# Two-layer encoder with feed-forward blocks, differential attention and gated convolution

A Trainium2 kernel in raw Bass, and a series of changes to it. Each change is traced through the code, then its result is given.

The kernel keeps the activations `x` in SBUF and runs `DEPTH` = 2 layers, each a feed-forward block, a mixing block with differential attention and gated convolution, and a second feed-forward block. The sync engine streams weight stages into two slots of `raw`; the scalar engine makes the rounded high part `wh`, the vector engine the remainder `wl`, and the tensor engine adds three products per tile in PSUM. Norm statistics over `D` come from squares (scalar engine), all but the last of them summed into `acc` (gpsimd), reduced by matmuls against `ones`, turned into an inverse root by `rsqrt` on the vector engine, and spread over all partitions by a matmul with `diag`. The engines are ordered by counting semaphores, most of whose thresholds are computed from the layer, pair and stage indices, and dependent vector instructions by `drain`. `RAW_CREDIT` and `READ_CREDIT` are increments given at the start, so that waits for "slot free" and "bank free" pass the first time.

## The inputs

The reference program's inputs, by name, type and shape:

~~~text
x: float32 [1, 512, 1024]
w_in: float32 [2, 1024, 8192]
b_gate: float32 [2, 2048]
conv_w: float32 [2, 3, 1024]
w_conv_out: float32 [2, 1024, 1024]
w_attn_out: float32 [2, 1024, 1024]
lam_vec: float32 [2, 4, 64]
subln_w: float32 [2, 128]
w_o: float32 [2, 1024, 1024]
ffn1_w13: float32 [2, 1024, 5632]
ffn1_w2: float32 [2, 2816, 1024]
ffn2_w13: float32 [2, 1024, 5632]
ffn2_w2: float32 [2, 2816, 1024]
norm_w: float32 [2, 6, 1024]
~~~

## The kernel

This version passes the check below.

~~~python
import math
import numpy as np
import concourse.bass as bass
from concourse import mybir
from contextlib import ExitStack
DEPTH = 2
D = 1024
T = 512
DFF = 2816
HEADS = 8
P = 128
KT = D // P
FT = DFF // P
UP = FT // 2
TT = T // P
HD = 64
EPS = 1e-6
SCALE = HD ** -0.5
STAGE = 2048
FFN = 2 * UP + UP
PAIRS = HEADS // 2
ATT = 6
MIX = ATT * PAIRS + 4 * 4 + 4
STAGES = 2 * FFN + MIX
M0 = FFN
GC0 = M0 + ATT * PAIRS
CO0 = GC0 + 4
AO0 = CO0 + 4
GA0 = AO0 + 4
WO0 = GA0 + 4
F20 = M0 + MIX
WIDE = 2 * 2 * UP + ATT * PAIRS + 8
RAW_CREDIT = 2
READ_CREDIT = 1
def encoder_kernel(nc, xT, w_in, w_conv_out, w_attn_out, w_o, ffn1_w13, ffn1_w2, ffn2_w13, ffn2_w2,
                   norm_wT, b_gateT, conv_wT, sublnT, lam_vec, ropeC, ropeS, ident_in, lam_const, out):
    f32, f32r, i32 = mybir.dt.float32, mybir.dt.float32r, mybir.dt.int32
    ALU, ACT, AX = mybir.AluOpType, mybir.ActivationFunctionType, mybir.AxisListType
    ds = bass.ds
    with ExitStack() as ctx:
        def sb(name, shape, dt=f32):
            return ctx.enter_context(nc.sbuf_tensor(name, shape, dt))
        def sem(name):
            return ctx.enter_context(nc.semaphore(name))
        x = sb("x", [P, KT, T])
        xh = sb("xh", [P, KT, T], f32r)
        xl = sb("xl", [P, KT, T], f32r)
        yw = sb("yw", [P, KT, T])
        hid = sb("hid", [P, FT, T])
        raw = sb("raw", [P, 2, STAGE])
        wh = sb("wh", [P, 2, STAGE], f32r)
        wl = sb("wl", [P, 2, STAGE], f32r)
        jit = sb("jit", [P, 2, 2, 2, T], f32r)
        aT = jit[:, :, :, :, :].rearrange("p a b c t -> p a (b c) t")
        qh = sb("qh", [P, T], f32r)
        ql = sb("ql", [P, T], f32r)
        kh = sb("kh", [P, 2, T], f32r)
        kl = sb("kl", [P, 2, T], f32r)
        vh = sb("vh", [P, TT, P], f32r)
        vl = sb("vl", [P, TT, P], f32r)
        cosT = sb("cosT", [P, T])
        sinT = sb("sinT", [P, T])
        rpre = sb("rpre", [P, T])
        acc = sb("acc", [P, T])
        sq = sb("sq", [P, 2, T])
        diag = sb("diag", [P, TT, P])
        ones = sb("ones", [P, P])
        ident = sb("ident", [P, P])
        nw = sb("nw", [P, DEPTH, 6, KT])
        bg = sb("bg", [P, DEPTH, 2, KT])
        cw = sb("cw", [P, DEPTH, 3, KT])
        sub = sb("sub", [P, DEPTH])
        lamc = sb("lamc", [P, 2, DEPTH])
        nlam = sb("nlam", [P, DEPTH])
        lsum = sb("lsum", [P, 2 * DEPTH])
        lexp = sb("lexp", [P, 2 * DEPTH])
        rv = sb("rv", [P, TT])
        rt = sb("rt", [P, TT])
        ry = sb("ry", [P, TT])
        mx = sb("mx", [P, 2])
        nmx = sb("nmx", [P, 2, 2])
        psums = sb("psums", [P, 2, 2])
        rsum = sb("rsum", [P, 2])
        c1 = sb("c1", [P, 2])
        gz, th, uz = yw[:, 0:2, :], yw[:, 2:4, :], yw[:, 4:6, :]
        zq, zk, zv = yw[:, 0:2, :], yw[:, 2:4, :], yw[:, 4:6, :]
        pm = yw[:, 6:8, :]
        convb = hid[:, 19:21, :]
        att = hid[:, 16:18, :]
        shuf = hid[:, 18, :]
        cu = hid[:, 21, :]
        gatez = hid[:, 16:18, :]
        gateth = hid[:, 18:20, :]
        lamv = hid[:, 0, 0:DEPTH * 4 * HD]
        PS = ctx.enter_context(nc.psum_tensor("PS", [P, 8, T], f32))
        SC, TR, OB = 4, 6, 7
        consts_in, x_in, y_out = sem("consts_in"), sem("x_in"), sem("y_out")
        cleared, params = sem("cleared"), sem("params")
        lam_sum, lam_exp = sem("lam_sum"), sem("lam_exp")
        w_loaded = [sem("w_loaded0"), sem("w_loaded1")]
        w_hi, w_lo, w_used = sem("w_hi"), sem("w_lo"), sem("w_used")
        x_ready, x_hi, xw_ready = sem("x_ready"), sem("x_hi"), sem("xw_ready")
        sq_ready, acc_done = sem("sq_ready"), sem("acc_done")
        stat, diag_ready, wide, r_ready = sem("stat"), sem("diag_ready"), sem("wide"), sem("r_ready")
        wide_read = sem("wide_read")
        gz_ready, th_ready, h_ready = sem("gz_ready"), sem("th_ready"), sem("h_ready")
        y_ready = sem("y_ready")
        y_scaled, co_read, ao_read = sem("y_scaled"), sem("co_read"), sem("ao_read")
        z_ready, q_hi, qk_lo = sem("z_ready"), sem("q_hi"), sem("qk_lo")
        v_tr, v_hi, v_lo = sem("v_tr"), sem("v_hi"), sem("v_lo")
        s_ready, s_max, s_exp = sem("s_ready"), sem("s_max"), sem("s_exp")
        c_ready, p_scaled, a_ready = sem("c_ready"), sem("p_scaled"), sem("a_ready")
        a_tr, a_hi, a_lo = sem("a_tr"), sem("a_hi"), sem("a_lo")
        pv, o_sq, o_stat, o_diag, o_wide, o_done = (sem("pv"), sem("o_sq"), sem("o_stat"), sem("o_diag"),
                                                    sem("o_wide"), sem("o_done"))
        conv_done = sem("conv_done")
        gate_z, gate_th, m_ready = sem("gate_z"), sem("gate_th"), sem("m_ready")
        N_CONST = 10
        block = ctx.enter_context(nc.Block())
        @block.sync
        def _(sp):
            for k in range(KT):
                sp.dma_start(x[:, k, :], xT[k * P:(k + 1) * P, :]).then_inc(x_in, 16)
            def load(L, s, slot, src):
                sp.wait_ge(w_lo, L * STAGES + s + (RAW_CREDIT - 1))
                sp.dma_start(raw[:, slot, :].rearrange("p (k c) -> p k c", c=src.shape[-1]), src) \
                    .then_inc(w_loaded[slot], 16)
            def wide_src(w, L, col):
                return w[L, :, ds(col, 256)].rearrange("(k p) c -> p k c", p=P)
            def deep_src(w, L, row):
                return w[L, ds(row, 2 * P), :].rearrange("(k p) c -> p k c", p=P)
            def ffn(L, s0, w13, w2):
                a = s0 % 2
                with sp.Fori(0, UP) as i:
                    load(L, s0 + i * 2, a, wide_src(w13, L, i * 256))
                    load(L, s0 + i * 2 + 1, 1 - a, wide_src(w13, L, i * 256 + DFF))
                s1 = s0 + 2 * UP
                with sp.Fori(0, UP // 2) as i:
                    load(L, s1 + i * 2, a, deep_src(w2, L, i * 4 * P))
                    load(L, s1 + i * 2 + 1, 1 - a, deep_src(w2, L, i * 4 * P + 2 * P))
                load(L, s1 + UP - 1, a, deep_src(w2, L, (UP - 1) * 2 * P))
            def four(L, s0, src):
                for n in range(4):
                    load(L, s0 + n, (s0 + n) % 2, src(n))
            with sp.Fori(0, DEPTH) as L:
                ffn(L, 0, ffn1_w13, ffn1_w2)
                with sp.Fori(0, PAIRS) as i:
                    for n, first in enumerate((3 * D, 4 * D, 5 * D, 0, D, 2 * D)):
                        load(L, M0 + i * ATT + n, (M0 + n) % 2, wide_src(w_in, L, i * 256 + first))
                four(L, GC0, lambda n: wide_src(w_in, L, 6 * D + n * 256))
                four(L, CO0, lambda n: deep_src(w_conv_out, L, n * 2 * P))
                four(L, AO0, lambda n: deep_src(w_attn_out, L, n * 2 * P))
                four(L, GA0, lambda n: wide_src(w_in, L, 7 * D + n * 256))
                four(L, WO0, lambda n: deep_src(w_o, L, n * 2 * P))
                ffn(L, F20, ffn2_w13, ffn2_w2)
            for k in range(KT):
                sp.wait_ge(x_ready, DEPTH * 3 * KT - KT + k + 1)
                sp.dma_start(out[k * P:(k + 1) * P, :], x[:, k, :]).then_inc(y_out, 16)
            sp.wait_ge(y_out, 16 * KT)
        @block.gpsimd
        def _(pool):
            pool.memset(ones[:, :], 1.0).then_inc(cleared, 1)
            for t in (kh, kl):
                pool.memset(t[:, :, :].bitcast(f32), 0.0).then_inc(cleared, 1)
            def sums(L, n):
                for k in range(1, KT - 1):
                    pool.wait_ge(sq_ready, L * (6 * KT) + n * KT + k + 1)
                    if k > 1:
                        pool.wait_ge(acc_done, L * 36 + n * 6 + k - 1)
                    pool.tensor_tensor(acc[:, :], acc[:, :], sq[:, k % 2, :], ALU.add).then_inc(acc_done, 1)
            with pool.Fori(0, DEPTH) as L:
                with pool.Fori(0, 6) as n:
                    sums(L, n)
        @block.scalar
        def _(act):
            for dst, src in ((nw, norm_wT), (bg, b_gateT), (cw, conv_wT), (sub, sublnT), (lamc, lam_const),
                             (cosT, ropeC), (sinT, ropeS), (ident, ident_in)):
                flat = dst[:, :] if len(dst.shape) == 2 else dst[:].rearrange(
                    "p a b -> p (a b)" if len(dst.shape) == 3 else "p a b c -> p (a b c)")
                act.dma_start(flat, src[:, :]).then_inc(consts_in, 16)
            act.dma_start(lamv, lam_vec.rearrange("l a d -> (l a d)").partition_broadcast(P)).then_inc(consts_in, 16)
            def split(L, s, slot, src=None, ready=(), first=False):
                act.wait_ge(w_loaded[slot], L * (8 * STAGES) + s * 8 + (16 - 8 * slot))
                if not first:
                    act.wait_ge(w_used, L * STAGES + s - 1)
                for q, v in ready:
                    act.wait_ge(q, v)
                if src is not None:
                    act.activation(jit[:, slot, 0, :, :], src, ACT.Copy)
                act.activation(wh[:, slot, :], raw[:, slot, :], ACT.Copy).then_inc(w_hi, 1)
            def square(L, n, k, src):
                if k >= 3:
                    act.wait_ge(acc_done, L * 36 + n * 6 + k - 2)
                act.activation(acc[:, :] if k == 0 else sq[:, k % 2, :], src, ACT.Square).then_inc(sq_ready, 1)
            def pre(L, n):
                for k in range(KT):
                    act.wait_ge(x_ready, L * (3 * KT) + ((n - 1) * KT + k + 1 if n else 0))
                    act.activation(xh[:, k, :], x[:, k, :], ACT.Copy, scale=nw[:, ds(L, 1), 2 * n, k]).then_inc(x_hi, 1)
                    square(L, 2 * n, k, x[:, k, :])
            def rms(L, n):
                act.wait_ge(wide, L * 6 + 2 * n + 1)
                act.activation(rpre[:, :], PS[:, 5, :], ACT.Copy).then_inc(r_ready, 1)
            def post(L, n):
                y0 = (0, 3 * KT, 4 * KT)[n]
                for m in range(KT):
                    act.wait_ge(y_ready, L * (5 * KT) + y0 + m + 1)
                    square(L, 2 * n + 1, m, PS[:, m, :])
                    act.activation(yw[:, m, :], PS[:, m, :], ACT.Copy, scale=nw[:, ds(L, 1), 2 * n + 1, m]) \
                       .then_inc(y_scaled, 1)
            def ffn(L, w, s0, n):
                a = s0 % 2
                G = (L * 2 + w) * UP
                pre(L, n)
                def step(i, s, last, first=False):
                    def up_src(ii):
                        return hid[:, ds(ii * 2, 2), :]
                    split(L, s + 2, a, None if not last else up_src(0), [(h_ready, G + 1)] if last else ())
                    if first:
                        rms(L, n)
                    act.wait_ge(gz_ready, G + i + 1)
                    act.activation(th, gz, ACT.Tanh, scale=0.5).then_inc(th_ready, 1)
                    split(L, s + 3, 1 - a, None if not last else up_src(1), [(h_ready, G + 2)] if last else ())
                step(0, s0, False, first=True)
                with act.Fori(1, UP - 1) as i:
                    step(i, s0 + i * 2, False)
                step(UP - 1, s0 + 2 * (UP - 1), True)
                s1 = s0 + 2 * UP
                with act.Fori(0, (UP - 3) // 2) as i:
                    split(L, s1 + i * 2 + 2, a, hid[:, ds(i * 4 + 4, 2), :], [(h_ready, G + i * 2 + 3)])
                    split(L, s1 + i * 2 + 3, 1 - a, hid[:, ds(i * 4 + 6, 2), :], [(h_ready, G + i * 2 + 4)])
                split(L, s1 + UP - 1, a, hid[:, FT - 2:FT, :], [(h_ready, G + UP)])
            act.wait_ge(lam_sum, 1)
            act.activation(lexp[:, :], lsum[:, :], ACT.Exp).then_inc(lam_exp, 1)
            act.wait_ge(x_in, 16 * KT)
            act.wait_ge(params, 1)
            act.wait_ge(cleared, 3)
            with act.Fori(0, DEPTH) as L:
                split(L, 0, 0, first=True)
                split(L, 1, 1, first=True)
                ffn(L, 0, 0, 0)
                split(L, M0, 1)
                post(L, 0)
                split(L, M0 + 1, 0)
                pre(L, 1)
                rms(L, 1)
                with act.Fori(0, PAIRS) as i:
                    A = L * PAIRS + i
                    s = M0 + i * ATT
                    def qk(hh):
                        act.wait_ge(z_ready, A * 3 + 2)
                        if hh:
                            act.wait_ge(s_ready, A * 8 + 4)
                        act.activation(qh[:, :], zq[:, hh, :], ACT.Copy)
                        act.activation(kh[0:HD, 0, :], zk[0:HD, hh, :], ACT.Copy)
                        act.activation(kh[HD:P, 1, :], zk[HD:P, hh, :], ACT.Copy).then_inc(q_hi, 1)
                    def softmax(j):
                        act.wait_ge(s_max, A * 8 + j + 1)
                        for c in range(2):
                            act.activation(pm[:, c, :], PS[:, SC + c, :], ACT.Exp, bias=nmx[:, j % 2, c:c + 1], scale=SCALE,
                                           accum_out=psums[:, j % 2, c:c + 1]).then_inc(s_exp, 1)
                        act.wait_ge(c_ready, A * 8 + j + 1)
                        act.activation(pm[:, 1, :], pm[:, 1, :], ACT.Copy, scale=c1[:, 1:2]).then_inc(p_scaled, 1)
                    def a_evac(j):
                        act.wait_ge(a_tr, A * 8 + j + 1)
                        if j % 4 == 0:
                            act.wait_ge(pv, A * 2 + j // 4)
                        act.activation(aT[:, 0, :, (j % 4) * P:(j % 4 + 1) * P],
                                       PS[:, TR, :].rearrange("p (k q) -> p k q", q=P), ACT.Copy).then_inc(a_hi, 1)
                    def v_evac(hh):
                        act.wait_ge(v_tr, A * 2 + hh + 1)
                        act.activation(vh[:, :, :], PS[:, TR, :].rearrange("p (k q) -> p k q", q=P), ACT.Copy).then_inc(v_hi, 1)
                    def o_evac(hh):
                        act.wait_ge(pv, A * 2 + hh + 1)
                        act.activation(sq[:, hh, :], PS[:, OB, :], ACT.Square)
                        act.activation(hid[:, ds(i * 2 + 8 + hh, 1), :], PS[:, OB, :].unsqueeze(1), ACT.Copy).then_inc(o_sq, 1)
                    split(L, s + 2, 1)
                    split(L, s + 3, 0)
                    split(L, s + 4, 1)
                    qk(0)
                    softmax(0)
                    v_evac(0)
                    softmax(1)
                    a_evac(0)
                    softmax(2)
                    a_evac(1)
                    softmax(3)
                    split(L, s + 5, 0)
                    qk(1)
                    a_evac(2)
                    softmax(4)
                    a_evac(3)
                    softmax(5)
                    o_evac(0)
                    a_evac(4)
                    softmax(6)
                    split(L, s + 6, 1)
                    v_evac(1)
                    a_evac(5)
                    softmax(7)
                    a_evac(6)
                    a_evac(7)
                    o_evac(1)
                    split(L, s + 7, 0)
                def gate(n, g, t, dst):
                    act.wait_ge(gate_z, L * 8 + 4 * g + t + 1)
                    for j in range(2):
                        ins = act.activation(dst[:, j, :], gatez[:, j, :], ACT.Tanh, scale=0.5,
                                             bias=bg[:, ds(L, 1), g, 2 * t + j])
                    ins.then_inc(gate_th, 1)
                for t in range(4):
                    if t < 2:
                        split(L, GC0 + t + 2, (GC0 + t) % 2)
                    else:
                        split(L, GC0 + t + 2, (GC0 + t) % 2, hid[:, 2 * t - 4:2 * t - 2, :], [(conv_done, L * PAIRS + t - 1)])
                    gate(GC0, 0, t, yw[:, 2 * t:2 * t + 2, :])
                for t in range(4):
                    if t < 2:
                        split(L, CO0 + t + 2, (CO0 + t) % 2, hid[:, 2 * t + 4:2 * t + 6, :], [(conv_done, L * PAIRS + t + 3)])
                    else:
                        split(L, CO0 + t + 2, (CO0 + t) % 2, hid[:, 2 * t + 4:2 * t + 6, :], [(o_done, L * HEADS + 2 * t - 2)])
                for t in range(2):
                    split(L, AO0 + t + 2, (AO0 + t) % 2, hid[:, 2 * t + 12:2 * t + 14, :], [(o_done, L * HEADS + 2 * t + 6)])
                split(L, AO0 + 4, AO0 % 2)
                for m in range(KT):
                    act.wait_ge(y_ready, L * (5 * KT) + 2 * KT + m + 1)
                    act.activation(hid[:, 8 + m, :], PS[:, m, :], ACT.Copy, scale=0.5).then_inc(ao_read, 1)
                split(L, AO0 + 5, (AO0 + 1) % 2)
                for t in range(4):
                    if t < 2:
                        split(L, GA0 + t + 2, (GA0 + t) % 2)
                    else:
                        split(L, GA0 + t + 2, (GA0 + t) % 2, hid[:, 2 * t - 4:2 * t - 2, :], [(m_ready, L * 4 + t - 1)])
                    gate(GA0, 1, t, gateth)
                for t in range(3):
                    if t < 2:
                        split(L, WO0 + t + 2, (WO0 + t) % 2, hid[:, 2 * t + 4:2 * t + 6, :], [(m_ready, L * 4 + t + 3)])
                    else:
                        split(L, F20, F20 % 2)
                post(L, 1)
                split(L, F20 + 1, (F20 + 1) % 2)
                ffn(L, 1, F20, 2)
                post(L, 2)
        @block.tensor
        def _(pe):
            pe.wait_ge(consts_in, 16 * 9)
            pe.wait_ge(cleared, 3)
            def product(bank, slot, off, xhi, xlo, start, stop):
                hi, lo = wh[:, slot, off:off + P], wl[:, slot, off:off + P]
                pe.matmul(PS[:, bank, :], hi, xhi, start=start, stop=False)
                pe.matmul(PS[:, bank, :], hi, xlo, start=False, stop=False)
                return pe.matmul(PS[:, bank, :], lo, xhi, start=False, stop=stop)
            def wide_ops(L, s, slot, ordinal, banks, norm=None):
                def step(k, j):
                    def run():
                        if k == 0 and j == 0:
                            pe.wait_ge(w_lo, L * STAGES + s + (RAW_CREDIT + 1))
                            pe.wait_ge(wide_read, L * WIDE + ordinal + (READ_CREDIT - 1))
                        if norm is not None and j == 0:
                            pe.wait_ge(xw_ready, L * (3 * KT) + norm * KT + k + 1)
                        mm = product(banks + j, slot, k * 256 + j * P, xh[:, k, :], xl[:, k, :], k == 0, k == KT - 1)
                        if k == KT - 1 and j == 1:
                            mm.then_inc(w_used, 1)
                    return run
                return [step(k, j) for k in range(KT) for j in range(2)]
            def wide_stage(*a, **kw):
                for op in wide_ops(*a, **kw):
                    op()
            def norm_stat(L, n):
                pe.wait_ge(acc_done, L * 36 + n * 6 + 6)
                pe.wait_ge(sq_ready, L * (6 * KT) + n * KT + KT)
                for t in range(TT):
                    pe.matmul(PS[:, 4, t:t + 1], acc[:, t * P:(t + 1) * P], ones[:, 0:1], start=True, stop=False)
                    mm = pe.matmul(PS[:, 4, t:t + 1], sq[:, 1, t * P:(t + 1) * P], ones[:, 0:1], start=False, stop=True)
                mm.then_inc(stat, 1)
            def norm_wide(L, n):
                pe.wait_ge(diag_ready, L * 6 + n + 1)
                pe.matmul(PS[:, 5, :], ones[:, :], diag[:, :, :], start=True, stop=True).then_inc(wide, 1)
            def deep_stage(L, s, slot, first, last, bank_free=None, y=None):
                pe.wait_ge(w_lo, L * STAGES + s + (RAW_CREDIT + 1))
                for m in (list(range(KT)) if last or bank_free is None else [4, 5, 6, 7, 0, 1, 2, 3]):
                    if bank_free is not None:
                        bank_free(m)
                    for kk in range(2):
                        mm = product(m, slot, kk * D + m * P, jit[:, slot, 0, kk, :], jit[:, slot, 1, kk, :],
                                     first and kk == 0, last and kk == 1)
                    if last:
                        mm.then_inc(y_ready, 1)
                if last:
                    pe.drain()
                    pe.sem_inc(w_used, 1)
                else:
                    mm.then_inc(w_used, 1)
            def ffn(L, s0, ordinal, n):
                a = s0 % 2
                wide_stage(L, s0, a, ordinal, 0, norm=n)
                norm_stat(L, 2 * n)
                wide_stage(L, s0 + 1, 1 - a, ordinal + 1, 2)
                norm_wide(L, 2 * n)
                with pe.Fori(1, UP) as i:
                    wide_stage(L, s0 + i * 2, a, ordinal + i * 2, 0)
                    wide_stage(L, s0 + i * 2 + 1, 1 - a, ordinal + i * 2 + 1, 2)
                s1 = s0 + 2 * UP
                def free(m):
                    if m == 0:
                        pe.wait_ge(wide_read, L * WIDE + ordinal + 2 * UP + READ_CREDIT)
                deep_stage(L, s1, a, True, False, free)
                with pe.Fori(0, (UP - 3) // 2 + 0) as i:
                    deep_stage(L, s1 + i * 2 + 1, 1 - a, False, False)
                    deep_stage(L, s1 + i * 2 + 2, a, False, False)
                deep_stage(L, s1 + UP - 2, 1 - a, False, False)
                deep_stage(L, s1 + UP - 1, a, False, True)
                norm_stat(L, 2 * n + 1)
                norm_wide(L, 2 * n + 1)
            with pe.Fori(0, DEPTH) as L:
                ffn(L, 0, 0, 0)
                norm_stat(L, 2)
                norm_wide(L, 2)
                o0 = 2 * UP
                with pe.Fori(0, PAIRS) as i:
                    A = L * PAIRS + i
                    ops = [wide_ops(L, M0 + i * ATT + n, (M0 + n) % 2, o0 + i * ATT + n, 2 * (n % 2), norm=1 if n == 0 else None) for n in range(ATT)]
                    for n in range(3):
                        for op in ops[n]:
                            op()
                    flow = ops[3] + ops[4] + ops[5]
                    def stage_work(n):
                        for _ in range(n):
                            flow.pop(0)()
                    def scores(j):
                        hh, qt = j // 4, j % 4
                        if qt == 0:
                            pe.wait_ge(qk_lo, A * 2 + hh + 1)
                        pe.wait_ge(s_exp, A * 16 + 2 * j)
                        q = slice(qt * P, (qt + 1) * P)
                        for c in range(2):
                            pe.matmul(PS[:, SC + c, :], qh[:, q], kh[:, c, :], start=True, stop=False)
                            pe.matmul(PS[:, SC + c, :], qh[:, q], kl[:, c, :], start=False, stop=False)
                            mm = pe.matmul(PS[:, SC + c, :], ql[:, q], kh[:, c, :], start=False, stop=True)
                        mm.then_inc(s_ready, 1)
                    def a_transpose(j):
                        pe.wait_ge(a_ready, A * 8 + j + 1)
                        pe.wait_ge(a_lo, A * 8 + j)
                        pe.wait_ge(v_lo, A * 2 + (1 if j < 5 else 2))
                        for kt in range(TT):
                            mm = pe.transpose(PS[:, TR, kt * P:(kt + 1) * P], att[:, j % 2, kt * P:(kt + 1) * P], ident[:, :])
                        mm.then_inc(a_tr, 1)
                    def v_transpose(hh):
                        pe.wait_ge(z_ready, A * 3 + 3)
                        pe.wait_ge(a_lo, A * 8 + (5 if hh else 0))
                        for kt in range(TT):
                            mm = pe.transpose(PS[:, TR, kt * P:(kt + 1) * P], zv[:, hh, kt * P:(kt + 1) * P], ident[:, :])
                        mm.then_inc(v_tr, 1)
                    def values(hh):
                        pe.wait_ge(a_lo, A * 8 + 4 * hh + 4)
                        pe.wait_ge(v_lo, A * 2 + hh + 1)
                        pe.wait_ge(o_done, A * 2 + hh)
                        for kt in range(TT):
                            pe.matmul(PS[:, OB, :], vh[:, kt, :], aT[:, 0, kt, :], start=(kt == 0), stop=False)
                            pe.matmul(PS[:, OB, :], vh[:, kt, :], aT[:, 1, kt, :], start=False, stop=False)
                            mm = pe.matmul(PS[:, OB, :], vl[:, kt, :], aT[:, 0, kt, :], start=False, stop=(kt == TT - 1))
                        mm.then_inc(pv, 1)
                    def out_stat(hh):
                        pe.wait_ge(o_sq, A * 2 + hh + 1)
                        for t in range(TT):
                            mm = pe.matmul(PS[:, OB, t:t + 1], sq[:, hh, t * P:(t + 1) * P], ones[:, 0:1], start=True, stop=True)
                        mm.then_inc(o_stat, 1)
                    def out_wide(hh):
                        pe.wait_ge(o_diag, A * 2 + hh + 1)
                        pe.matmul(PS[:, OB, :], ones[:, :], diag[:, :, :], start=True, stop=True).then_inc(o_wide, 1)
                    scores(0)
                    stage_work(5)
                    v_transpose(0)
                    scores(1)
                    stage_work(5)
                    a_transpose(0)
                    scores(2)
                    stage_work(5)
                    a_transpose(1)
                    scores(3)
                    stage_work(5)
                    a_transpose(2)
                    scores(4)
                    stage_work(5)
                    a_transpose(3)
                    scores(5)
                    stage_work(5)
                    values(0)
                    a_transpose(4)
                    scores(6)
                    stage_work(3)
                    v_transpose(1)
                    stage_work(2)
                    out_stat(0)
                    a_transpose(5)
                    scores(7)
                    stage_work(4)
                    out_wide(0)
                    a_transpose(6)
                    stage_work(2)
                    a_transpose(7)
                    stage_work(2)
                    values(1)
                    stage_work(2)
                    out_stat(1)
                    stage_work(3)
                    out_wide(1)
                o1 = o0 + ATT * PAIRS
                for t in range(4):
                    wide_stage(L, GC0 + t, (GC0 + t) % 2, o1 + t, 2 * (t % 2))
                for t in range(4):
                    def gates_read(m):
                        if m == 0:
                            pe.wait_ge(wide_read, L * WIDE + o1 + 4 + READ_CREDIT)
                        if m == 4:
                            pe.wait_ge(o_done, L * HEADS + HEADS)
                    deep_stage(L, CO0 + t, (CO0 + t) % 2, t == 0, t == 3, gates_read if t == 0 else None)
                for t in range(4):
                    def conv_read(m):
                        pe.wait_ge(co_read, L * KT + (m + 1 if m < 4 else 8))
                    deep_stage(L, AO0 + t, (AO0 + t) % 2, t == 0, t == 3, conv_read if t == 0 else None)
                pe.wait_ge(ao_read, L * KT + KT)
                for t in range(4):
                    wide_stage(L, GA0 + t, (GA0 + t) % 2, o1 + 4 + t, 2 * (t % 2))
                for t in range(4):
                    def gates_read2(m):
                        if m == 0:
                            pe.wait_ge(wide_read, L * WIDE + o1 + 8 + READ_CREDIT)
                    deep_stage(L, WO0 + t, (WO0 + t) % 2, t == 0, t == 3, gates_read2 if t == 0 else None)
                norm_stat(L, 3)
                norm_wide(L, 3)
                ffn(L, F20, o1 + 8, 2)
        @block.vector
        def _(dve):
            for _ in range(RAW_CREDIT):
                dve.memset(rv[:, :], 0.0).then_inc(w_lo, 1)
                dve.drain()
            for _ in range(READ_CREDIT):
                dve.memset(rv[:, :], 0.0).then_inc(wide_read, 1)
            dve.wait_ge(consts_in, 16 * 9)
            for n in (1, 5):
                dve.tensor_scalar(nw[:, :, n, :], nw[:, :, n, :], 0.5, None, ALU.mult)
            dve.tensor_scalar(bg[:, :, :, :], bg[:, :, :, :], 0.5, None, ALU.mult)
            dve.tensor_tensor(sub[:, :], sub[:, :], lamc[:, 1, :], ALU.mult)
            lv = lamv.rearrange("p (l a b d) -> p (l a) b d", l=DEPTH, a=2, b=2)
            prod = hid[:, 1, 0:DEPTH * 2 * HD].rearrange("p (l d) -> p l d", d=HD)
            dve.tensor_tensor(prod, lv[:, :, 0, :], lv[:, :, 1, :], ALU.mult)
            dve.drain()
            dve.tensor_reduce(lsum[:, :], prod, AX.X, ALU.add).then_inc(lam_sum, 1)
            dve.wait_ge(lam_exp, 1)
            le = lexp[:, :].rearrange("p (l a) -> p l a", a=2)
            dve.tensor_tensor(nlam[:, :], le[:, :, 1], le[:, :, 0], ALU.subtract)
            dve.drain()
            dve.tensor_tensor(nlam[:, :], nlam[:, :], lamc[:, 0, :], ALU.subtract).then_inc(params, 1)
            dve.drain()
            def rsqrt(bank_cols, count, done):
                dve.tensor_scalar(rv[:, :], bank_cols, 1.0 / count, EPS, ALU.mult, ALU.add)
                dve.drain()
                dve.tensor_scalar(rt[:, :].bitcast(i32), rv[:, :].bitcast(i32), 1, None, ALU.logical_shift_right)
                dve.drain()
                dve.tensor_scalar(ry[:, :].bitcast(i32), rt[:, :].bitcast(i32), -1.0, float(0x5F3759DF), ALU.mult, ALU.add)
                for _ in range(3):
                    dve.drain()
                    dve.tensor_tensor(rt[:, :], ry[:, :], ry[:, :], ALU.mult)
                    dve.drain()
                    dve.scalar_tensor_tensor(out=rt[:, :], in0=rt[:, :], scalar=-0.5, in1=rv[:, :], op0=ALU.mult, op1=ALU.mult)
                    dve.drain()
                    dve.scalar_tensor_tensor(out=ry[:, :], in0=rt[:, :], scalar=1.5, in1=ry[:, :], op0=ALU.add, op1=ALU.mult)
                dve.drain()
                dve.tensor_tensor(diag[:, :, :], ident[:, :].unsqueeze(1).to_broadcast([P, TT, P]),
                                  ry[:, :].unsqueeze(2).to_broadcast([P, TT, P]), ALU.mult).then_inc(done, 1)
                dve.drain()
            def split(L, s, slot, src=None):
                dve.wait_ge(w_hi, L * STAGES + s + 1)
                if src is not None:
                    dve.tensor_tensor(jit[:, slot, 1, :, :], src, jit[:, slot, 0, :, :].bitcast(f32), ALU.subtract)
                dve.tensor_tensor(wl[:, slot, :], raw[:, slot, :], wh[:, slot, :].bitcast(f32), ALU.subtract).then_inc(w_lo, 1)
            def pre(L, n):
                for k in range(KT):
                    dve.wait_ge(x_hi, L * (3 * KT) + n * KT + k + 1)
                    dve.scalar_tensor_tensor(out=xl[:, k, :], in0=x[:, k, :], scalar=nw[:, ds(L, 1), 2 * n, k],
                                             in1=xh[:, k, :].bitcast(f32), op0=ALU.mult, op1=ALU.subtract).then_inc(xw_ready, 1)
                dve.wait_ge(stat, L * 6 + 2 * n + 1)
                rsqrt(PS[:, 4, 0:TT], D, diag_ready)
            def post(L, n):
                dve.wait_ge(stat, L * 6 + 2 * n + 2)
                rsqrt(PS[:, 4, 0:TT], D, diag_ready)
                dve.wait_ge(wide, L * 6 + 2 * n + 2)
                dve.wait_ge(y_scaled, L * (3 * KT) + n * KT + KT)
                for k in range(KT):
                    dve.tensor_tensor(yw[:, k, :], PS[:, 5, :], yw[:, k, :], ALU.mult)
                    dve.drain()
                    dve.tensor_tensor(x[:, k, :], x[:, k, :], yw[:, k, :], ALU.add).then_inc(x_ready, 1)
            def rows(t):
                return t.unsqueeze(1).to_broadcast([P, 2, T])
            def scaled(dst, bank, done):
                dve.tensor_tensor(dst, PS[:, bank:bank + 2, :], rows(rpre[:, :]), ALU.mult).then_inc(done, 1)
            def used(L, s):
                dve.wait_ge(w_used, L * STAGES + s + 1)
            def ffn(L, w, s0, n):
                a = s0 % 2
                G = (L * 2 + w) * UP
                pre(L, n)
                def step(i, s, last):
                    split(L, s + 2, a, hid[:, 0:2, :] if last else None)
                    used(L, s)
                    dve.wait_ge(r_ready, L * 3 + n + 1)
                    scaled(gz, 0, wide_read)
                    dve.drain()
                    dve.sem_inc(gz_ready, 1)
                    split(L, s + 3, 1 - a, hid[:, 2:4, :] if last else None)
                    used(L, s + 1)
                    scaled(uz, 2, wide_read)
                    dve.wait_ge(th_ready, G + i + 1)
                    dve.scalar_tensor_tensor(out=gz, in0=th, scalar=1.0, in1=gz, op0=ALU.add, op1=ALU.mult)
                    dve.drain()
                    dve.scalar_tensor_tensor(out=hid[:, ds(i * 2, 2), :], in0=gz, scalar=0.5, in1=uz,
                                             op0=ALU.mult, op1=ALU.mult).then_inc(h_ready, 1)
                    dve.drain()
                with dve.Fori(0, UP - 1) as i:
                    step(i, s0 + i * 2, False)
                step(UP - 1, s0 + 2 * (UP - 1), True)
                s1 = s0 + 2 * UP
                with dve.Fori(0, (UP - 3) // 2) as i:
                    split(L, s1 + i * 2 + 2, a, hid[:, ds(i * 4 + 4, 2), :])
                    split(L, s1 + i * 2 + 3, 1 - a, hid[:, ds(i * 4 + 6, 2), :])
                split(L, s1 + UP - 1, a, hid[:, FT - 2:FT, :])
            with dve.Fori(0, DEPTH) as L:
                split(L, 0, 0)
                split(L, 1, 1)
                ffn(L, 0, 0, 0)
                split(L, M0, 1)
                post(L, 0)
                split(L, M0 + 1, 0)
                pre(L, 1)
                with dve.Fori(0, PAIRS) as i:
                    A = L * PAIRS + i
                    s = M0 + i * ATT
                    def rope(z, bank):
                        scaled(z, bank, wide_read)
                        dve.drain()
                        for hh in range(2):
                            dve.stream_shuffle(shuf, z[:, hh, :], list(range(8, 16)) + list(range(8)) + list(range(16, 32)))
                            dve.drain()
                            dve.tensor_tensor(shuf, shuf, sinT[:, :], ALU.mult)
                            dve.tensor_tensor(z[:, hh, :], z[:, hh, :], cosT[:, :], ALU.mult)
                            dve.drain()
                            ins = dve.tensor_tensor(z[:, hh, :], z[:, hh, :], shuf, ALU.add)
                            if hh == 0:
                                dve.drain()
                        ins.then_inc(z_ready, 1)
                    def qk(hh):
                        dve.wait_ge(q_hi, A * 2 + hh + 1)
                        dve.tensor_tensor(ql[:, :], zq[:, hh, :], qh[:, :].bitcast(f32), ALU.subtract)
                        dve.tensor_tensor(kl[0:HD, 0, :], zk[0:HD, hh, :], kh[0:HD, 0, :].bitcast(f32), ALU.subtract)
                        dve.tensor_tensor(kl[HD:P, 1, :], zk[HD:P, hh, :], kh[HD:P, 1, :].bitcast(f32), ALU.subtract) \
                           .then_inc(qk_lo, 1)
                    def row_max(j):
                        dve.wait_ge(s_ready, A * 8 + j + 1)
                        dve.tensor_reduce(mx[:, :], PS[:, SC:SC + 2, :], AX.X, ALU.max)
                        dve.drain()
                        dve.tensor_scalar(nmx[:, j % 2, :], mx[:, :], -SCALE, None, ALU.mult).then_inc(s_max, 1)
                    def combine(j):
                        dve.wait_ge(s_exp, A * 16 + 2 * j + 2)
                        dve.reciprocal(rsum[:, :], psums[:, j % 2, :])
                        dve.drain()
                        dve.tensor_scalar(c1[:, 1:2], rsum[:, 1:2], nlam[:, ds(L, 1)], None, ALU.mult).then_inc(c_ready, 1)
                        dve.wait_ge(p_scaled, A * 8 + j + 1)
                        if j >= 2:
                            dve.wait_ge(a_tr, A * 8 + j - 1)
                        dve.scalar_tensor_tensor(out=att[:, j % 2, :], in0=pm[:, 0, :], scalar=rsum[:, 0:1], in1=pm[:, 1, :],
                                                 op0=ALU.mult, op1=ALU.add).then_inc(a_ready, 1)
                    def a_evac(j):
                        dve.wait_ge(a_hi, A * 8 + j + 1)
                        sl = slice((j % 4) * P, (j % 4 + 1) * P)
                        dve.tensor_tensor(aT[:, 1, :, sl], PS[:, TR, :].rearrange("p (k q) -> p k q", q=P),
                                          aT[:, 0, :, sl].bitcast(f32), ALU.subtract).then_inc(a_lo, 1)
                    def v_evac(hh):
                        dve.wait_ge(v_hi, A * 2 + hh + 1)
                        dve.tensor_tensor(vl[:, :, :], PS[:, TR, :].rearrange("p (k q) -> p k q", q=P),
                                          vh[:, :, :].bitcast(f32), ALU.subtract).then_inc(v_lo, 1)
                    def out_norm(hh):
                        dve.wait_ge(o_stat, A * 2 + hh + 1)
                        rsqrt(PS[:, OB, 0:TT], P, o_diag)
                    def out_scale(hh):
                        dve.wait_ge(o_wide, A * 2 + hh + 1)
                        o = hid[:, ds(i * 2 + 8 + hh, 1), :]
                        dve.scalar_tensor_tensor(out=o, in0=o, scalar=sub[:, ds(L, 1)], in1=PS[:, OB, :].unsqueeze(1),
                                                 op0=ALU.mult, op1=ALU.mult).then_inc(o_done, 1)
                    def conv(hh):
                        yc = hid[:, ds(i * 2 + hh, 1), :].rearrange("p a t -> p (a t)")
                        w3 = [cw[:, ds(L, 1), n, ds(i * 2 + hh, 1)] for n in range(3)]
                        ins = dve.tensor_tensor(cu, PS[:, 2 + hh, :], rpre[:, :], ALU.mult)
                        if hh:
                            ins.then_inc(wide_read, 1)
                        dve.drain()
                        dve.tensor_tensor(cu, cu, yc, ALU.mult)
                        dve.drain()
                        dve.tensor_scalar(yc, cu, w3[1], None, ALU.mult)
                        dve.drain()
                        dve.scalar_tensor_tensor(out=yc[:, 1:T], in0=cu[:, 0:T - 1], scalar=w3[0], in1=yc[:, 1:T],
                                                 op0=ALU.mult, op1=ALU.add)
                        dve.drain()
                        dve.scalar_tensor_tensor(out=yc[:, 0:T - 1], in0=cu[:, 1:T], scalar=w3[2], in1=yc[:, 0:T - 1],
                                                 op0=ALU.mult, op1=ALU.add)
                        dve.drain()
                        return dve.tensor_tensor(yc, yc, convb[:, hh, :], ALU.mult)
                    dve.wait_ge(r_ready, L * 3 + 2)
                    used(L, s)
                    rope(zq, 0)
                    split(L, s + 2, 1)
                    used(L, s + 1)
                    rope(zk, 2)
                    split(L, s + 3, 0)
                    used(L, s + 2)
                    scaled(zv, 0, wide_read)
                    dve.drain()
                    dve.sem_inc(z_ready, 1)
                    split(L, s + 4, 1)
                    qk(0)
                    row_max(0)
                    combine(0)
                    v_evac(0)
                    row_max(1)
                    combine(1)
                    a_evac(0)
                    row_max(2)
                    combine(2)
                    a_evac(1)
                    row_max(3)
                    combine(3)
                    used(L, s + 3)
                    scaled(convb, 2, wide_read)
                    split(L, s + 5, 0)
                    qk(1)
                    a_evac(2)
                    row_max(4)
                    combine(4)
                    a_evac(3)
                    row_max(5)
                    combine(5)
                    a_evac(4)
                    row_max(6)
                    combine(6)
                    used(L, s + 4)
                    scaled(hid[:, ds(i * 2, 2), :], 0, wide_read)
                    split(L, s + 6, 1)
                    v_evac(1)
                    out_norm(0)
                    a_evac(5)
                    row_max(7)
                    combine(7)
                    out_scale(0)
                    a_evac(6)
                    a_evac(7)
                    out_norm(1)
                    used(L, s + 5)
                    conv(0)
                    dve.drain()
                    conv(1).then_inc(conv_done, 1)
                    out_scale(1)
                    split(L, s + 7, 0)
                    dve.drain()
                for t in range(4):
                    if t < 2:
                        split(L, GC0 + t + 2, (GC0 + t) % 2)
                    else:
                        split(L, GC0 + t + 2, (GC0 + t) % 2, hid[:, 2 * t - 4:2 * t - 2, :])
                    used(L, GC0 + t)
                    dve.wait_ge(gate_th, L * 8 + t)
                    scaled(gatez, 2 * (t % 2), wide_read)
                    dve.drain()
                    dve.sem_inc(gate_z, 1)
                for t in range(3):
                    split(L, CO0 + t + 2, (CO0 + t) % 2, hid[:, 2 * t + 4:2 * t + 6, :])
                dve.wait_ge(gate_th, L * 8 + 4)
                for m in range(KT):
                    dve.wait_ge(y_ready, L * (5 * KT) + KT + m + 1)
                    dve.scalar_tensor_tensor(out=hid[:, m, :], in0=yw[:, m, :], scalar=1.0, in1=PS[:, m, :],
                                             op0=ALU.add, op1=ALU.mult).then_inc(co_read, 1)
                split(L, CO0 + 5, (CO0 + 3) % 2, hid[:, 10:12, :])
                for t in range(4):
                    if t < 2:
                        split(L, AO0 + t + 2, (AO0 + t) % 2, hid[:, 2 * t + 12:2 * t + 14, :])
                    else:
                        split(L, AO0 + t + 2, (AO0 + t) % 2)
                dve.wait_ge(ao_read, L * KT + KT)
                for t in range(4):
                    if t < 2:
                        split(L, GA0 + t + 2, (GA0 + t) % 2)
                    else:
                        split(L, GA0 + t + 2, (GA0 + t) % 2, hid[:, 2 * t - 4:2 * t - 2, :])
                    used(L, GA0 + t)
                    scaled(gatez, 2 * (t % 2), wide_read)
                    dve.drain()
                    dve.sem_inc(gate_z, 1)
                    dve.wait_ge(gate_th, L * 8 + 5 + t)
                    dve.scalar_tensor_tensor(out=gateth, in0=gateth, scalar=1.0, in1=hid[:, 8 + 2 * t:10 + 2 * t, :],
                                             op0=ALU.add, op1=ALU.mult)
                    dve.drain()
                    dve.scalar_tensor_tensor(out=hid[:, 2 * t:2 * t + 2, :], in0=hid[:, 2 * t:2 * t + 2, :], scalar=0.5,
                                             in1=gateth, op0=ALU.mult, op1=ALU.add).then_inc(m_ready, 1)
                    dve.drain()
                for t in range(3):
                    if t < 2:
                        split(L, WO0 + t + 2, (WO0 + t) % 2, hid[:, 2 * t + 4:2 * t + 6, :])
                    else:
                        split(L, F20, F20 % 2)
                post(L, 1)
                split(L, F20 + 1, (F20 + 1) % 2)
                ffn(L, 1, F20, 2)
                post(L, 2)
def rope_tables():
    rot = HD // 4
    half = rot // 2
    inv = (np.float32(500000.0) ** (-np.arange(0, rot, 2, dtype=np.float32) / np.float32(rot))).astype(np.float32)
    ang = np.arange(T, dtype=np.float32)[None, :] * inv[:, None]
    cos, sin = np.cos(ang).astype(np.float32), np.sin(ang).astype(np.float32)
    C, S = np.ones((P, T), np.float32), np.zeros((P, T), np.float32)
    for base in (0, HD):
        C[base:base + half], C[base + half:base + rot] = cos, cos
        S[base:base + half], S[base + half:base + rot] = -sin, sin
    return C, S
def kernel(**inputs):
    import concourse.bacc as _bacc
    from concourse.bass_utils import run_bass_kernel_spmd as _run
    a = {k: np.asarray(v) for k, v in inputs.items()}
    C, S = rope_tables()
    init = [0.8 - 0.6 * math.exp(-0.3 * l) for l in range(DEPTH)]
    lam_const = np.broadcast_to(np.array(init + [1.0 - v for v in init], np.float32), (P, 2 * DEPTH))
    def columns(v):
        return v.reshape(-1, P).T
    arrays = {
        "xT": a["x"][0].T, "w_in": a["w_in"], "w_conv_out": a["w_conv_out"], "w_attn_out": a["w_attn_out"],
        "w_o": a["w_o"], "ffn1_w13": a["ffn1_w13"], "ffn1_w2": a["ffn1_w2"], "ffn2_w13": a["ffn2_w13"],
        "ffn2_w2": a["ffn2_w2"], "norm_wT": columns(a["norm_w"]), "b_gateT": columns(a["b_gate"]),
        "conv_wT": columns(a["conv_w"]), "sublnT": columns(a["subln_w"]), "lam_vec": a["lam_vec"],
        "ropeC": C, "ropeS": S, "ident_in": np.eye(P, dtype=np.float32), "lam_const": lam_const,
    }
    arrays = {f"in_{k}": np.ascontiguousarray(v) for k, v in arrays.items()}
    nc = _bacc.Bacc("TRN2", target_bir_lowering=False, num_devices=1)
    args = [nc.dram_tensor(k, v.shape, mybir.dt.from_np(v.dtype), kind="ExternalInput").ap() for k, v in arrays.items()]
    out = nc.dram_tensor("out_0", (D, T), mybir.dt.float32, kind="ExternalOutput").ap()
    encoder_kernel(nc, *args, out)
    r = _run(nc, [arrays], core_ids=[0])
    return np.ascontiguousarray(r.results[0]["out_0"].T)[None]
~~~

## The check

Each version is built for the chip and then run in the instruction-level simulator with its race detector on. The run must end, and the outputs must be finite and agree with the reference within bounds. A version can fail by a data race (a PSUM bank conflict among them), a semaphore race, a deadlock, NaN or inf, wrong values, a read of memory that it has not written, or a refusal by the build. The simulator fills memory that was never written with NaN and refuses most reads of bytes that still belong to an earlier tile.

## Change 1, to the kernel above

~~~diff
--- before.py
+++ after.py
@@ -233,7 +233,6 @@
             act.activation(lexp[:, :], lsum[:, :], ACT.Exp).then_inc(lam_exp, 1)
             act.wait_ge(x_in, 16 * KT)
             act.wait_ge(params, 1)
-            act.wait_ge(cleared, 3)
             with act.Fori(0, DEPTH) as L:
                 split(L, 0, 0, first=True)
                 split(L, 1, 1, first=True)
~~~

The change removes the scalar engine's `act.wait_ge(cleared, 3)`, which stood before its loop over layers, and leaves the tensor engine's wait on `cleared` in place. Two things are to be checked: whether the gpsimd memset of `kh` is still ordered before the scalar engine's writes of `kh` in `qk`, and whether no earlier scalar instruction touches `ones`, `kh` or `kl`.

`cleared` receives three increments, one from each memset of `ones`, `kh` and `kl`, and `pe.wait_ge(cleared, 3)` stands ahead of the tensor engine's first matmul. Every increment of `w_used` is made by the tensor engine behind that wait. In the pairs loop the vector engine passes `used(L, s + 1)`, which needs `w_used` at 35 in layer 0, before `rope(zk, 2)` gives the second `z_ready`. The scalar engine's `qk(0)` opens with `act.wait_ge(z_ready, A * 3 + 2)`, a threshold of 2 for A = 0. The chain from memset through `cleared`, `w_used` and `z_ready` therefore puts the clearing of `kh` before both scalar writes of it.

Ahead of that first `qk(0)`, the scalar engine's DMAs fill `nw`, `bg`, `cw`, `sub`, `lamc`, `cosT`, `sinT`, `ident` and `lamv`. Its activations write `lexp`, `jit`, `wh`, `xh`, `acc`, `sq`, `rpre` and `yw`, and read `lsum`, `raw`, `x`, `nw`, `hid`, `yw` and `PS`. `ones` is read only by matmuls, and `kl` is written by the vector engine after `q_hi`, which `qk` itself increments. No earlier scalar instruction touches a cleared buffer.

Verdict: it passes the check.

Result: the version passed the check.

## Change 2, to the kernel above

~~~diff
--- before.py
+++ after.py
@@ -418,7 +418,7 @@
                 o0 = 2 * UP
                 with pe.Fori(0, PAIRS) as i:
                     A = L * PAIRS + i
-                    ops = [wide_ops(L, M0 + i * ATT + n, (M0 + n) % 2, o0 + i * ATT + n, 2 * (n % 2), norm=1 if n == 0 else None) for n in range(ATT)]
+                    ops = [wide_ops(L, M0 + i * ATT + n, (M0 + n) % 2, o0 + i * ATT + n, 2 * (n % 2)) for n in range(ATT)]
                     for n in range(3):
                         for op in ops[n]:
                             op()
~~~

The change drops `norm=1` from the first of the `wide_ops` in the pairs loop, so that stage no longer waits on `xw_ready`. Two things are to be checked: whether the waits in `norm_stat(L, 2)` order every write of `xh` before the first `product`, and whether the wait on `diag_ready` in `norm_wide(L, 2)` orders every write of `xl` before it.

In `pre(L, 1)` each of the eight copies into `xh` carries `then_inc(x_hi, 1)` and is followed by a `square` that increments `sq_ready`. `norm_stat(L, 2)` waits for `sq_ready` at L * 48 + 24, which only the eighth square of this `pre` supplies, and the scalar queue, strict FIFO by the Trainium skill's PSUM page, holds every copy ahead of that square. The copies are counted directly as well: the vector engine's `pre(L, 1)` waits for `x_hi` up to L * 24 + 16 before its `rsqrt`, so all eight have completed before `diag_ready` moves.

The vector engine writes the eight slices of `xl`, waits on `stat`, then runs `rsqrt`. A `dve.drain()` there precedes the multiply that increments `diag_ready`, and the same page says a drain waits for the engine to go fully idle, so the `xl` writes are finished. `diag_ready` counts 1, 2, 3 over `pre(L, 0)`, `post(L, 0)`, `pre(L, 1)`, and `norm_wide(L, 2)` awaits L * 6 + 3. The tensor engine issues the pairs loop's first `product` behind that wait, so both operands are complete.

Verdict: it passes the check.

Result: the version passed the check.

## Change 3, to the kernel above

~~~diff
--- before.py
+++ after.py
@@ -31,7 +31,8 @@
 F20 = M0 + MIX
 WIDE = 2 * 2 * UP + ATT * PAIRS + 8
 RAW_CREDIT = 2
-READ_CREDIT = 1
+READ_CREDIT = 2
+CREDIT = 1
 def encoder_kernel(nc, xT, w_in, w_conv_out, w_attn_out, w_o, ffn1_w13, ffn1_w2, ffn2_w13, ffn2_w2,
                    norm_wT, b_gateT, conv_wT, sublnT, lam_vec, ropeC, ropeS, ident_in, lam_const, out):
     f32, f32r, i32 = mybir.dt.float32, mybir.dt.float32r, mybir.dt.int32
@@ -154,7 +155,7 @@
                 four(L, WO0, lambda n: deep_src(w_o, L, n * 2 * P))
                 ffn(L, F20, ffn2_w13, ffn2_w2)
             for k in range(KT):
-                sp.wait_ge(x_ready, DEPTH * 3 * KT - KT + k + 1)
+                sp.wait_ge(x_ready, DEPTH * 3 * KT - KT + k + 1 + CREDIT)
                 sp.dma_start(out[k * P:(k + 1) * P, :], x[:, k, :]).then_inc(y_out, 16)
             sp.wait_ge(y_out, 16 * KT)
         @block.gpsimd
~~~

The change raises `READ_CREDIT` to 2, adds a constant `CREDIT` of 1, and adds `CREDIT` to the `x_ready` threshold before each output DMA. Two things are to be checked: whether the initial `wide_read` increments, made by memsets of `rv`, are legally ordered and match every shifted threshold, and whether the increments of `x_ready` reach the largest threshold that the sync engine awaits.

The vector engine's first loop writes `rv` and follows each memset with `dve.drain()`. The second loop, `for _ in range(READ_CREDIT)`, issues `dve.memset(rv[:, :], 0.0).then_inc(wide_read, 1)` with no drain and no wait. At `READ_CREDIT` = 2 it issues two in a row, both writing all of `rv`. Nothing makes the second wait for the first, so the two writes are unordered: a data race on `rv`. Both store the same zeros, so a chip would not be harmed by this; the check's rule is what breaks. The thresholds themselves match: `wide_ops` awaits `ordinal + 1` where it awaited `ordinal`, and `free`, `gates_read` and `gates_read2` add `READ_CREDIT`.

`x_ready` is incremented only by `post`, eight times for each of three calls in each of two layers, 48 in all. The sync engine's last wait, at k = 7, is 48 - 8 + 7 + 1 + 1 = 49. That threshold is never reached, a second fault that leaves the last output DMA unissued. It lies at the end of the program, whereas the memsets are among the vector engine's first instructions and have no wait before them, so the race is met first.

Verdict: it fails with a data race.

Result: the version failed with a data race.

~~~text
RaceCondition: Single-core race (core 0)
WRITE(rv) without proper synchronization with prior op WRITE(rv) which is DVE instruction #3, but this WRITE is only synchronized with DVE instructions through #2.
Prior Instruction I-5022 : DVE Memset out=[dt.float32@rv_set:[[4, 128], [1, 4]]] mode=Const constant=0  update:S[wide_read]++1
Current Instruction I-5023 : DVE Memset out=[dt.float32@rv_set:[[4, 128], [1, 4]]] mode=Const constant=0  update:S[wide_read]++1
~~~

## Change 4, to the kernel above

~~~diff
--- before.py
+++ after.py
@@ -31,7 +31,8 @@
 F20 = M0 + MIX
 WIDE = 2 * 2 * UP + ATT * PAIRS + 8
 RAW_CREDIT = 2
-READ_CREDIT = 1
+READ_CREDIT = 2
+CREDIT = 1
 def encoder_kernel(nc, xT, w_in, w_conv_out, w_attn_out, w_o, ffn1_w13, ffn1_w2, ffn2_w13, ffn2_w2,
                    norm_wT, b_gateT, conv_wT, sublnT, lam_vec, ropeC, ropeS, ident_in, lam_const, out):
     f32, f32r, i32 = mybir.dt.float32, mybir.dt.float32r, mybir.dt.int32
@@ -154,7 +155,7 @@
                 four(L, WO0, lambda n: deep_src(w_o, L, n * 2 * P))
                 ffn(L, F20, ffn2_w13, ffn2_w2)
             for k in range(KT):
-                sp.wait_ge(x_ready, DEPTH * 3 * KT - KT + k + 1)
+                sp.wait_ge(x_ready, DEPTH * 3 * KT - KT + k + 1 + CREDIT)
                 sp.dma_start(out[k * P:(k + 1) * P, :], x[:, k, :]).then_inc(y_out, 16)
             sp.wait_ge(y_out, 16 * KT)
         @block.gpsimd
@@ -430,7 +431,7 @@
                         hh, qt = j // 4, j % 4
                         if qt == 0:
                             pe.wait_ge(qk_lo, A * 2 + hh + 1)
-                        pe.wait_ge(s_exp, A * 16 + 2 * j)
+                        pe.wait_ge(s_exp, A * 16 + 2 * j + CREDIT)
                         q = slice(qt * P, (qt + 1) * P)
                         for c in range(2):
                             pe.matmul(PS[:, SC + c, :], qh[:, q], kh[:, c, :], start=True, stop=False)
@@ -439,21 +440,21 @@
                         mm.then_inc(s_ready, 1)
                     def a_transpose(j):
                         pe.wait_ge(a_ready, A * 8 + j + 1)
-                        pe.wait_ge(a_lo, A * 8 + j)
+                        pe.wait_ge(a_lo, A * 8 + j + CREDIT)
                         pe.wait_ge(v_lo, A * 2 + (1 if j < 5 else 2))
                         for kt in range(TT):
                             mm = pe.transpose(PS[:, TR, kt * P:(kt + 1) * P], att[:, j % 2, kt * P:(kt + 1) * P], ident[:, :])
                         mm.then_inc(a_tr, 1)
                     def v_transpose(hh):
                         pe.wait_ge(z_ready, A * 3 + 3)
-                        pe.wait_ge(a_lo, A * 8 + (5 if hh else 0))
+                        pe.wait_ge(a_lo, A * 8 + (5 if hh else 0) + CREDIT)
                         for kt in range(TT):
                             mm = pe.transpose(PS[:, TR, kt * P:(kt + 1) * P], zv[:, hh, kt * P:(kt + 1) * P], ident[:, :])
                         mm.then_inc(v_tr, 1)
                     def values(hh):
-                        pe.wait_ge(a_lo, A * 8 + 4 * hh + 4)
+                        pe.wait_ge(a_lo, A * 8 + 4 * hh + 4 + CREDIT)
                         pe.wait_ge(v_lo, A * 2 + hh + 1)
-                        pe.wait_ge(o_done, A * 2 + hh)
+                        pe.wait_ge(o_done, A * 2 + hh + CREDIT)
                         for kt in range(TT):
                             pe.matmul(PS[:, OB, :], vh[:, kt, :], aT[:, 0, kt, :], start=(kt == 0), stop=False)
                             pe.matmul(PS[:, OB, :], vh[:, kt, :], aT[:, 1, kt, :], start=False, stop=False)
@@ -512,7 +513,7 @@
                         if m == 0:
                             pe.wait_ge(wide_read, L * WIDE + o1 + 4 + READ_CREDIT)
                         if m == 4:
-                            pe.wait_ge(o_done, L * HEADS + HEADS)
+                            pe.wait_ge(o_done, L * HEADS + HEADS + CREDIT)
                     deep_stage(L, CO0 + t, (CO0 + t) % 2, t == 0, t == 3, gates_read if t == 0 else None)
                 for t in range(4):
                     def conv_read(m):
@@ -534,7 +535,10 @@
             for _ in range(RAW_CREDIT):
                 dve.memset(rv[:, :], 0.0).then_inc(w_lo, 1)
                 dve.drain()
+            for credited in (a_lo, o_done, x_ready):
+                dve.sem_inc(credited, CREDIT)
             for _ in range(READ_CREDIT):
+                dve.drain()
                 dve.memset(rv[:, :], 0.0).then_inc(wide_read, 1)
             dve.wait_ge(consts_in, 16 * 9)
             for n in (1, 5):
@@ -660,7 +664,7 @@
                         dve.drain()
                         dve.tensor_scalar(nmx[:, j % 2, :], mx[:, :], -SCALE, None, ALU.mult).then_inc(s_max, 1)
                     def combine(j):
-                        dve.wait_ge(s_exp, A * 16 + 2 * j + 2)
+                        dve.wait_ge(s_exp, A * 16 + 2 * j + 2 + CREDIT)
                         dve.reciprocal(rsum[:, :], psums[:, j % 2, :])
                         dve.drain()
                         dve.tensor_scalar(c1[:, 1:2], rsum[:, 1:2], nlam[:, ds(L, 1)], None, ALU.mult).then_inc(c_ready, 1)
@@ -766,7 +770,7 @@
                     else:
                         split(L, GC0 + t + 2, (GC0 + t) % 2, hid[:, 2 * t - 4:2 * t - 2, :])
                     used(L, GC0 + t)
-                    dve.wait_ge(gate_th, L * 8 + t)
+                    dve.wait_ge(gate_th, L * 8 + t + CREDIT)
                     scaled(gatez, 2 * (t % 2), wide_read)
                     dve.drain()
                     dve.sem_inc(gate_z, 1)
~~~

The change raises `READ_CREDIT` to 2, adds `CREDIT` to several semaphore thresholds, and has the vector engine increment `a_lo`, `o_done` and `x_ready` once at the start. Two things are to be checked: whether `s_exp` and `gate_th` can reach their raised thresholds in `scores`, `combine` and the gate loop, and whether the scalar engine's waits on `x_ready` and `o_done` still imply finished data.

`softmax` makes two increments of `s_exp`, and the loop `for credited in (a_lo, o_done, x_ready)` leaves that semaphore out. `scores(0)` awaits 1 at A = 0, but the first increment follows `s_max`, which follows the `s_ready` of `scores(0)` itself. `gate_th` closes a like circle: t = 0 awaits 1 before the `gate_z` that the gate needs. Both faults stand behind `pre(0, 1)`, whose squares `norm_stat(L, 2)` awaits.

`x_ready` starts at 1, and the scalar engine's `pre` is not raised, so `pre(0, 1)` at k = 0 awaits 1 and passes before `post(0, 0)` has updated `x`. The scalar engine's last wait on `acc_done`, in `square(0, 1, 7)`, is 6 + 5 = 11. Gpsimd's `sums` makes a twelfth addition into `acc` at k = 6. Uncredited, `x_ready` covered it, since `post` needs `stat`, which `norm_stat` gives after `acc_done` 12. Now `square(0, 2, 0)`, with no wait for k < 3, overwrites `acc` unordered with that addition: a data race. The scalar waits on `o_done` pass one increment early too, but later.

Verdict: it fails with a data race.

Result: the version failed with a data race.

~~~text
RaceCondition: Single-core race (core 0)
WRITE(acc) without proper synchronization with prior op WRITE(acc) which is Pool instruction #21, but this WRITE is only synchronized with Pool instructions through #20.
Prior Instruction I-558 :  PL TensorTensor wait:S[acc_done]>=R[Pool_tmp_555] out=[dt.float32@acc_set:[[512, 128], [1, 512]]] in=[dt.float32@acc_set:[[512, 128], [1, 512]], dt.float32@sq_set:[[1024, 128], [1, 512]]] op=AluOpType.add  update:S[acc_done]++1
Current Instruction I-981 : ACT Activation out=[dt.float32@acc_set:[[512, 128], [1, 512]]] in=[dt.float32@x_set:[[4096, 128], [1, 512]], 0, 1, 0] func=ActivationFunctionType.Square  update:S[sq_ready]++1
~~~

## Change 5, to the kernel above

~~~diff
--- before.py
+++ after.py
@@ -632,6 +632,7 @@
                 post(L, 0)
                 split(L, M0 + 1, 0)
                 pre(L, 1)
+                dve.wait_ge(r_ready, L * 3 + 2)
                 with dve.Fori(0, PAIRS) as i:
                     A = L * PAIRS + i
                     s = M0 + i * ATT
@@ -704,7 +705,6 @@
                                                  op0=ALU.mult, op1=ALU.add)
                         dve.drain()
                         return dve.tensor_tensor(yc, yc, convb[:, hh, :], ALU.mult)
-                    dve.wait_ge(r_ready, L * 3 + 2)
                     used(L, s)
                     rope(zq, 0)
                     split(L, s + 2, 1)
~~~

The change moves the vector engine's wait on `r_ready` from inside the pairs loop to just before it, so it runs once per layer. Two things are to be checked: whether `rpre` keeps the value from `rms(L, 1)` through all `PAIRS` iterations, and whether the scalar engine can reach that `rms` without needing anything the vector engine does after the moved wait.

`rpre` is written only by `rms`, three times per layer: in the first `ffn`, after `pre(L, 1)`, and in the second `ffn`. Each write increments `r_ready`, so L * 3 + 2 is the count after `rms(L, 1)`. The next write, `rms(L, 2)`, stands behind the scalar engine's pairs loop and awaits `wide` at L * 6 + 5. That count needs `diag_ready` from the vector engine's `pre(L, 2)`, which follows all four pair iterations. `r_ready` is only ever incremented, so once passed, the threshold stays passed, and every `scaled` and `conv` in the loop reads the same finished `rpre`.

`rms(L, 1)` awaits `wide` at L * 6 + 3, from `norm_wide(L, 2)`, which awaits `diag_ready` at L * 6 + 3. The `rsqrt` at the end of the vector engine's `pre(L, 1)` gives that increment, ahead of the moved wait. The weight splits for `M0` and `M0 + 1` and the writes of `xl` also precede it. Between `pre(L, 1)` and the old place only the loop head, the assignments of `A` and `s`, and function definitions stand, so in the first iteration the wait falls at the same point in the vector engine's order. No circle arises.

Verdict: it passes the check.

Result: the version passed the check.
